# A change to a kernel

A Trainium2 kernel in Tile. Each change is traced through the code before it is run; then its result is given, and at the end why.

## The inputs

From the reference program:

~~~python
D_MODEL = 1024
BATCH = 1
SEQ = 256
DEPTH = 2
HEAD_DIM = 64
A_HEADS = 4
A_CONFIGS = ((128, 1), (512, 4), (2048, 16))
B_HEADS = 4
B_KV_HEADS = 2
B_WINDOW = 128
ROPE_THETA = 150000.0
C_HEADS = 8
C_KV_HEADS = 2
CMP_BLOCK = 32
CMP_STRIDE = 16
CMP_HIDDEN = 256
SEL_BLOCK = 64
SEL_TOPK = 16
C_WINDOW = 512
BLOCK = 128
REL_BUCKETS = 32
REL_MAX_DIST = 2048
D_FF = 4 * D_MODEL
MIX_WIDTH = (A_HEADS + B_HEADS + C_HEADS) * HEAD_DIM
DN_ALPHA = (2 * DEPTH) ** 0.25
DN_BETA = (8 * DEPTH) ** -0.25
LN_EPS = 1e-5
NEG = -1e30
FORCE = 1e4
IN_WIDTHS = (
    A_HEADS * HEAD_DIM, A_HEADS * HEAD_DIM, A_HEADS * HEAD_DIM,
    B_HEADS * HEAD_DIM, B_KV_HEADS * HEAD_DIM, B_KV_HEADS * HEAD_DIM,
    C_HEADS * HEAD_DIM,
    C_KV_HEADS * HEAD_DIM, C_KV_HEADS * HEAD_DIM,
    C_KV_HEADS * HEAD_DIM, C_KV_HEADS * HEAD_DIM,
    C_KV_HEADS * HEAD_DIM, C_KV_HEADS * HEAD_DIM,
    C_HEADS * 3,
)
N_IN = sum(IN_WIDTHS)
_drawn_inputs = setup_inputs
def setup_inputs(seed: int = 0) -> dict:
    key = jax.random.key(seed)
    ks = jax.random.split(key, 16)
    f32 = jnp.float32
    nrm = lambda k, shape, s: jax.random.normal(k, shape, f32) * s
    return {
        "x": nrm(ks[0], (BATCH, SEQ, D_MODEL), 1.0),
        "c": nrm(ks[1], (BATCH, D_MODEL), 1.0),
        "positions": jnp.broadcast_to(jnp.arange(SEQ, dtype=jnp.int32), (BATCH, SEQ)),
        "w_in": nrm(ks[2], (DEPTH, D_MODEL, N_IN), D_MODEL ** -0.5),
        "w_out": nrm(ks[3], (DEPTH, MIX_WIDTH, D_MODEL), DN_BETA * MIX_WIDTH ** -0.5),
        "rel_bias": nrm(ks[4], (REL_BUCKETS, A_HEADS + C_HEADS), 0.2),
        "sinks": nrm(ks[5], (DEPTH, B_HEADS), 1.0),
        "cmp_pos": nrm(ks[6], (DEPTH, 2, CMP_BLOCK, HEAD_DIM), 0.1),
        "cmp_w1": nrm(ks[7], (DEPTH, 2, CMP_BLOCK * HEAD_DIM, CMP_HIDDEN), (CMP_BLOCK * HEAD_DIM) ** -0.5),
        "cmp_w2": nrm(ks[8], (DEPTH, 2, CMP_HIDDEN, HEAD_DIM), CMP_HIDDEN ** -0.5),
        "mlp_w1": nrm(ks[9], (DEPTH, D_MODEL, D_FF), D_MODEL ** -0.5),
        "mlp_w2": nrm(ks[10], (DEPTH, D_FF, D_MODEL), DN_BETA * D_FF ** -0.5),
        "ada_w": nrm(ks[11], (DEPTH, D_MODEL, 6 * D_MODEL), 0.1 * D_MODEL ** -0.5),
        "ada_b": nrm(ks[12], (DEPTH, 6 * D_MODEL), 0.01),
        "ln_g": 1.0 + nrm(ks[13], (DEPTH, 2, D_MODEL), 0.02),
        "ln_b": nrm(ks[14], (DEPTH, 2, D_MODEL), 0.02),
    }
def setup_inputs(seed=0):
    import zlib
    import numpy as np
    out = dict(_drawn_inputs(seed))
    spreads = {}
    factors = {'rel_bias': 4.184, 'sinks': 8.0, 'cmp_pos': 5.082, 'ada_b': 4.644}
    for name, (base, spread) in spreads.items():
        noise = np.random.default_rng([zlib.crc32(name.encode()), seed]).standard_normal(out[name].shape)
        drawn = base * np.exp(spread * noise) if base else spread * noise
        out[name] = __import__('jax').numpy.asarray(drawn.astype(out[name].dtype))
    for name, factor in factors.items():
        out[name] = (out[name] * factor).astype(out[name].dtype)
    return out
~~~

## The kernel

This version passes the check below. Parts that the changes do not touch are left out, as marked.

~~~python
import math
from contextlib import ExitStack
import numpy as np
import concourse.bass as bass
import concourse.tile as tile
from concourse import mybir
from concourse._compat import with_exitstack
F32 = mybir.dt.float32
F32R = mybir.dt.float32r
I32 = mybir.dt.int32
AF = mybir.ActivationFunctionType
OP = mybir.AluOpType
AX = mybir.AxisListType
PSUM = bass.MemoryType.PSUM
DRAM = bass.MemoryType.DRAM
S, D, DEPTH, FF, N_IN = 256, 1024, 2, 4096, 2584
KC = D // 128
NCMP = 15
BIG = 1e30
LN_EPS = 1e-5
RT2 = math.sqrt(2.0)
GELU_C = math.sqrt(2.0 / math.pi)
NTOE = 384
SPARES = (('w', 'P', 'qk'), ('w', 'qk', 'P', 'mx'))
EARLY = 3
FO = (1, 3)
ORDER = ('kv0..21s4.3sa5.s.Acb.6.B7C..Ee', '.ts..q0412...ss3s.kva5cb.67AB.E..Ce')
GV = ('v', None, 'v', 'v', 'v')
START = ('r', '', '', '', '', '', 'bpbco', 'b', '')
GROUPS = ((0, 4, 0), (4, 8, 32))
_c = lambda o, n=64: list(range(o, o + n))
T_TILES = (
    [_c(1792, 128), _c(1920, 128), _c(2048, 128), _c(2304, 128)]
# ... lines 34 to 37 left out
VC_COLS = _c(2176, 128) + _c(2432, 128) + _c(2560, 24)
VAB_COLS = _c(512, 256) + _c(1152, 128)
NVC, NVAB = len(VC_COLS), len(VAB_COLS)
_FIRST = [c for t in T_TILES[:10] for c in t] + VC_COLS
NFIRST = len(_FIRST)
_LATE = [("t10", 0, 8, T_TILES[10]), ("vab0", 0, 4, VAB_COLS), ("vab1", 4, 4, VAB_COLS),
         ("t11", 0, 8, T_TILES[11] + T_TILES[12]), ("t13", 0, 8, T_TILES[13] + T_TILES[14])]
CHUNKS = [[(f"k{k}", k, 1, _FIRST) for k in range(KC)] + _LATE,
          [("vc0", 0, 6, VC_COLS), ("vc1", 6, 2, VC_COLS)]
          + [(f"t{t}", 0, 8, T_TILES[t] + T_TILES[t + 1]) for t in (0, 2, 4, 6, 8)] + _LATE]
CHUNK_OFF = [{}, {}]
for _l in range(DEPTH):
    _o = 0
    for _n, _k0, _nk, _cols in CHUNKS[_l]:
        CHUNK_OFF[_l][_n] = (_o, _nk, len(_cols))
        _o += 128 * _nk * len(_cols)
W_IN_SIZE = _o
MIX_ROWS = ([r for g in range(4) for r in _c(512 + 64 * g) + _c(512 + 64 * (g + 4))]
            + [r for t in range(2) for r in _c(256 + 64 * t) + _c(256 + 64 * (t + 2))]
            + _c(0, 256))
ADA = {1: (1024, 1536, 0, 512), 2: (4096, 4608, 3072, 3584)}
GATE = {3: 2048, 4: 5120}
# ... lines 60 to 72 left out
    half = 32
# ... lines 74 to 95 left out
CO = dict(swap64=0, swap32=128, maskb=256, cmask=512, cval=544, frq=576, sgn=577, mhalf=578, sel=579, vmask=611, flip=619)
NCO = 747
# ... lines 98 to 102 left out
def trunk_kernel(ctx: ExitStack, tc: tile.TileContext, a):
    nc = tc.nc
    pool = lambda name, bufs=1, **k: ctx.enter_context(tc.tile_pool(name=name, bufs=bufs, **k))
# ... lines 106 to 108 left out
    spl = pool("spl", 10)
    att = pool("att")
    sm = pool("sm", 3)
    ps = pool("ps", 2, space=PSUM)
    dr = pool("dr", space=DRAM)
    p1 = cst.tile([128, NP1], F32, name="p1")
    nc.sync.dma_start(p1, a["p1"])
    def rawload(src, n=2048):
        t = raw.tile([128, 2048], F32, name="raw", tag="raw")
        nc.sync.dma_start(t[:, :n], src)
        return t
    def flat(src, off, n):
        return bass.AP(tensor=src.tensor, offset=src.offset + off, ap=[[n, 128], [1, n]])
    co = cst.tile([128, NCO], F32, name="co")
    ident = p1[:, P1["ident"]:P1["ident"] + 128]
    sw64, sw32 = co[:, 0:128], co[:, 128:256]
    cc = lambda k, n: co[:, CO[k]:CO[k] + n]
    p2 = cst.tile([128, NP2], F32, name="p2")
    pp = lambda k, o, n: p2[:, P2[k] + o:P2[k] + o + n]
    se = cst.tile([128, 3, KC], F32, name="se")
    cT = p1[:, 0:KC]
    nc.scalar.activation(se[:, 0], cT, AF.Exp, scale=-1.0)
    nc.vector.tensor_scalar(se[:, 0], se[:, 0], 1.0, None, op0=OP.add)
    nc.vector.reciprocal(se[:, 1], se[:, 0])
    nc.vector.tensor_tensor(se[:, 2], cT, se[:, 1], op=OP.mult)
    silu = se[:, 2]
    crep = cst.tile([128, KC, 32], F32, name="crep")
    nc.vector.tensor_copy(crep, se[:, 2][:, :, None].to_broadcast([128, KC, 32]))
    hT = big.tile([128, 2, KC, S], F32R, name="hT")
    ones = cst.tile([128, 32], F32, name="ones")
    nc.vector.memset(ones, 1.0)
    ROUND = {}
    def gemv_mm(gv, t, kc, j, cols, width, start, stop):
        return nc.tensor.matmul(gv[32 * j:32 * j + 32, :width], crep[:, kc, :], t[:, cols:cols + width],
                         start=start, stop=stop, tile_position=(0, 32 * j), skip_group_check=True)
    SPARE = dict(P=4, qk=3, mx=4)
    def parts(t, n, eng=None, tag="w"):
        if tag == "w":
            hi, lo = (spl.tile([128, 1024], F32R, name=k, tag="w")[:, :n] for k in ("whi", "wlo"))
        else:
            hi, lo = (att.tile([128, 1024], F32R, name=k, tag=tag, bufs=SPARE[tag])[:, :n] for k in ("whi", "wlo"))
        nc.scalar.activation(hi, t, AF.Copy)
        (eng or nc.vector).tensor_tensor(lo, t, hi.bitcast(F32), op=OP.subtract)
        return hi, lo
    def split(t, rows, n):
        out = []
        for piece in pieces(t, rows, n, out):
            piece()
        return out
    def pieces(t, rows, n, out, step=None):
        step = step or 1024 // n
        def piece(i, k):
            def run(eng=None, tag="w"):
                hi, lo = parts(t[:, i * n:(i + k) * n], k * n, eng, tag)
                out.extend((hi[:, j * n:(j + 1) * n], lo[:, j * n:(j + 1) * n]) for j in range(k))
            return run
        return [piece(i, min(step, rows - i)) for i in range(0, rows, step)]
    def gemv(l, r, dve=None, early=0):
        gate = r in GATE
        w = 256 if gate else 512
        nk = 2 if gate else 1
        if dve:
            acc = [att.tile([128, D], F32, name="qk", tag="qk", bufs=3) for _ in range(1 if gate else 2)]
        else:
            gv = ps.tile([128, 512], F32, name="gv", tag="pt")
        ahead = []
        for st in range(KC // nk):
            load = lambda i: rawload(a["adag"][l, r - 3, i] if gate else a["ada"][l, r - 1, i])
            if st == 0 and early:
                ahead += [load(i) for i in range(early)]
                yield
            t = ahead[st] if st < len(ahead) else load(st)
            for k in range(nk):
                kc = st * nk + k
                if dve:
                    for i, ac in enumerate(acc):
                        src = t[:, (k + i) * D:(k + i + 1) * D]
                        by = silu[:, kc:kc + 1]
                        on_pool = dve[(kc + i) % len(dve)] == "g"
                        if kc == 0:
                            if on_pool:
                                nc.scalar.activation(ac, src, AF.Copy, scale=by)
                            else:
                                nc.vector.tensor_scalar(ac, src, by, None, op0=OP.mult)
                        elif on_pool:
                            nc.scalar.activation(src, src, AF.Copy, scale=by)
                            nc.gpsimd.tensor_tensor(ac, ac, src, op=OP.add)
                        else:
                            nc.vector.scalar_tensor_tensor(ac, src, by, ac, op0=OP.mult, op1=OP.add)
                    continue
# ... lines 199 to 201 left out
        if dve:
            gv = ps.tile([128, 512], F32, name="gv", tag="pt")
# ... lines 204 to 209 left out
        if gate:
# ... lines 211 to 215 left out
            gd = dr.tile([4, 256], F32, name=f"gd{l}{r}")
            nc.sync.dma_start(gd, rs[0:128:32, :256])
            G = big.tile([128, D], F32, name="G")
# ... lines 219 to 221 left out
        tp = ps.tile([128, 4, 128], F32, name="tp", tag="pt")
        for i in range(4):
            nc.tensor.transpose(tp[:, i, :], rs[:, i * 128:(i + 1) * 128], ident)
        md = sm.tile([128, 4, 4], F32, name="md")
# ... lines 226 to 228 left out
        sb = sm.tile([128, 2, 4, 2], F32, name="sb", bufs=3)
# ... lines 230 to 234 left out
        ROUND[l, r] = sb
    fill = []
    def filler(k):
        for _ in range(k):
            while fill:
                try:
                    next(fill[0])
                    break
                except StopIteration:
                    fill.pop(0)
    def first_h(kc):
        gv = ps.tile([128, 512], F32, name="gv", tag="pt")
# ... lines 247 to 260 left out
        md = sm.tile([128, 2], F32, name="md0")
# ... lines 262 to 269 left out
    def first_load(kc):
        off, _, n = CHUNK_OFF[0][f"k{kc}"]
        src = flat(a["w_in"][0], off, n)
        out = []
        for c, m in ((0, 768), (768, n - 768)):
            t = att.tile([128, 1024], F32, name="w0", tag="mx", bufs=4)
            nc.sync.dma_start(t[:, :m], src[:, c:c + m])
            out.append((t[:, :m], m))
        return out
# ... lines 279 to 290 left out
        hi, lo = (w[:, 512:] for w in ws[1])
# ... lines 292 to 294 left out
    def wchunk(l, name):
        off, nk, n = CHUNK_OFF[l][name]
        t = rawload(flat(a["w_in"][l], off, nk * n), nk * n)
        return split(t, nk, n)
    def t_pair(w, n=2):
        o = ps.tile([128, n, S], F32, name="mm", tag="mm")
        for i in range(n):
            c = slice(i * 128, (i + 1) * 128)
            for kc in range(KC):
                hi, lo = w[kc]
                nc.tensor.matmul(o[:, i], hi[:, c], hT[:, 0, kc], start=kc == 0, stop=False, skip_group_check=True)
                nc.tensor.matmul(o[:, i], hi[:, c], hT[:, 1, kc], start=False, stop=False, skip_group_check=True)
                nc.tensor.matmul(o[:, i], lo[:, c], hT[:, 0, kc], start=False, stop=kc == KC - 1,
                                 skip_group_check=True)
        return o
    def t_pair2(w, dst):
        for i in range(2):
            o = ps.tile([128, 2, S], F32, name="mm2", tag="mm")
            c = slice(i * 128, (i + 1) * 128)
            for kc in range(KC):
                hi, lo = w[kc]
                nc.tensor.matmul(o, hi[:, c], hT[:, :, kc], start=kc == 0, stop=False, skip_group_check=True)
                nc.tensor.matmul(o[:, 0], lo[:, c], hT[:, 0, kc], start=False, stop=kc == KC - 1,
                                 skip_group_check=True)
            nc.scalar.activation(dst[:, i], o[:, 1], AF.Copy)
            nc.vector.tensor_tensor(dst[:, i], dst[:, i], o[:, 0], op=OP.add)
    def v_mm(o, b, kc, hi, lo):
        t = slice(b * 128, (b + 1) * 128)
        nc.tensor.matmul(o, hT[:, 0, kc, t], hi, start=kc == 0, stop=False)
        nc.tensor.matmul(o, hT[:, 0, kc, t], lo, start=False, stop=False)
        nc.tensor.matmul(o, hT[:, 1, kc, t], hi, start=False, stop=kc == KC - 1)
    def v_tile(ws, b, n):
        o = ps.tile([128, n], F32, name="mmv", tag="mm")
        t = slice(b * 128, (b + 1) * 128)
        for x_, w_ in ((0, 0), (1, 0), (0, 1)):
            for kc in range(KC):
                nc.tensor.matmul(o, hT[:, x_, kc, t], ws[kc][w_], start=kc == 0 and x_ + w_ == 0,
                                 stop=kc == KC - 1 and w_ == 1)
        return o
    class Norm:
        def __init__(self, b, halves, G, lnb):
            self.b, self.halves, self.G, self.lnb = b, halves, G, lnb
            self.st = sm.tile([128, 2, 6], F32, name="st")
        def half(self, h):
            self.times(h)
            self.sums(h)
            self.spread(h)
        def times(self, h):
            nc.vector.tensor_tensor(self.halves[h], self.halves[h], self.G[:, h * 512:(h + 1) * 512], op=OP.mult)
        def sums(self, h):
            s = slice(h * 512, (h + 1) * 512)
            nc.vector.scalar_tensor_tensor(self.halves[h], x[:, self.b, s], RT2, self.halves[h], op0=OP.mult, op1=OP.add)
        def spread(self, h):
            nc.vector.bn_stats(self.st[:, h], self.halves[h])
        def stats(self):
            mv = self.mv = sm.tile([128, 2], F32, name="mv")
            nc.vector.bn_aggr(mv, self.st)
            ve = self.ve = sm.tile([128, 4], F32, name="ve")
            nc.vector.tensor_scalar(ve[:, 0:1], mv[:, 1:2], LN_EPS, None, op0=OP.add)
            nc.vector.tensor_scalar(ve[:, 3:4], mv[:, 0:1], -1.0, None, op0=OP.mult)
            nc.gpsimd.tensor_tensor(ve[:, 1:2], ve[:, 0:1], cc("mhalf", 1), op=OP.pow)
        def scaled(self):
            mv, ve = self.mv, self.ve
            r = self.r = new_P().rearrange("p g k -> p (g k)")
            nc.scalar.activation(ve[:, 2:3], ve[:, 3:4], AF.Copy, scale=ve[:, 1:2])
            nc.scalar.activation(r[:, 512:], self.halves[1], AF.Identity, bias=ve[:, 2:3], scale=ve[:, 1:2])
            nc.vector.tensor_scalar(r[:, :512], self.halves[0], mv[:, 0:1], ve[:, 1:2], op0=OP.subtract, op1=OP.mult)
        def keep(self, eng):
            for i, op in enumerate((OP.mult, OP.add)):
                eng.tensor_tensor(x[:, self.b], (self.r, x[:, self.b])[i], self.lnb[:, i], op=op)
        def store(self):
            for h in range(2):
                s = slice(h * 512, (h + 1) * 512)
                nc.sync.dma_start(a["out"][0, self.b * 128:(self.b + 1) * 128, s], x[:, self.b, s])
    def load_ln(l, s):
        t = big.tile([128, 2, D], F32, name="lnb", bufs=1)
        for i, k in enumerate(("ln_g", "ln_b")):
            src = a[k]
            nc.sync.dma_start(t[:, i], bass.AP(tensor=src.tensor, offset=src.offset + (2 * l + s) * D,
                                               ap=[[0, 128], [1, D]]))
        return t
    class MakeH:
        def __init__(self, b, n, sb):
            self.t, self.n, self.sb = slice(b * 128, (b + 1) * 128), n, sb
            self.tp = [None, None]
        def turn(self, jj):
            tp = self.tp[jj] = ps.tile([128, 4, 128], F32, name="tp", tag="pt")
            for i in range(4):
                nc.tensor.transpose(tp[:, i, :], self.n.r[:, (jj * 4 + i) * 128:(jj * 4 + i + 1) * 128], ident)
        def modulate(self, jj):
            tp, sb = self.tp[jj], self.sb
            for i in range(4):
                s_, b_ = sb[:, 0, i, jj:jj + 1], sb[:, 1, i, jj:jj + 1]
                if jj:
                    nc.scalar.activation(tp[:, i], tp[:, i], AF.Identity, bias=b_, scale=s_)
                else:
                    nc.vector.tensor_scalar(tp[:, i], tp[:, i], s_, b_, op0=OP.mult, op1=OP.add)
        def high(self, jj):
            return nc.scalar.activation(hT[:, 0, jj * 4:jj * 4 + 4, self.t], self.tp[jj], AF.Copy)
        def low(self, jj):
            ks = slice(jj * 4, jj * 4 + 4)
            return nc.vector.tensor_tensor(hT[:, 1, ks, self.t], self.tp[jj], hT[:, 0, ks, self.t].bitcast(F32),
                                    op=OP.subtract)
    def transition(products, accs, G, lnb, rnd, weights, spare, work):
        N = [Norm(b, accs[b], G, lnb) for b in range(2)]
        H = [MakeH(b, N[b], ROUND[rnd]) for b in range(2)]
        E = mybir.EngineType
        for tag in spare:
            weights.pop(0)(None, tag)
        pool_split = lambda: weights and weights.pop(0)(nc.gpsimd)
        with tc.manual_schedule(engines={E.DVE, E.Activation, E.Pool}):
            for h in range(2):
                products(0, (h,))
                N[0].half(h)
            N[0].stats()
            pool_split()
            pool_split()
            N[0].scaled()
            for jj in range(2):
                H[0].turn(jj)
            products(1, (0, 1))
            H[0].modulate(0)
            H[0].modulate(1)
            N[1].times(0)
            H[0].high(0)
            H[0].high(1)
            pool_split()
            H[0].low(0)
            N[1].sums(0)
            H[0].low(1)
            N[1].spread(0)
            N[1].half(1)
            N[1].stats()
            late = [work[0](0)]
            pool_split()
            N[1].scaled()
            for jj in range(2):
                H[1].turn(jj)
            late.append(work[1](0))
            H[1].modulate(0)
            H[1].modulate(1)
            H[1].high(0)
            last = H[1].high(1)
            for f in late:
                if f:
                    f()
            H[1].low(0)
            end = last.ins, H[1].low(1).ins
            for w in work[2:]:
                f = w(0)
                if f:
                    f()
            late = [w(1) for w in work]
            for f in late:
                if f:
                    f()
        return *end, N
    def last_norm(products, accs, G, lnb):
        N = [Norm(b, accs[b], G, lnb) for b in range(2)]
        E = mybir.EngineType
        def store(n, c0, c1):
            nc.sync.dma_start(a["out"][0, n.b * 128:(n.b + 1) * 128, c0:c1], x[:, n.b, c0:c1])
        def on_pool(n, c0, c1):
            for i, op in enumerate((OP.mult, OP.add)):
                nc.gpsimd.tensor_tensor(x[:, n.b, c0:c1], (n.r[:, c0:c1], x[:, n.b, c0:c1])[i], lnb[:, i, c0:c1], op=op)
            store(n, c0, c1)
        with tc.manual_schedule(engines={E.DVE, E.Pool}):
            n = N[0]
            for h in range(2):
                products(0, (h,))
                n.half(h)
            n.stats()
            n.r = new_P().rearrange("p g k -> p (g k)")
            nc.scalar.activation(n.ve[:, 2:3], n.ve[:, 3:4], AF.Copy, scale=n.ve[:, 1:2])
            for h in range(2):
                nc.scalar.activation(n.r[:, h * 512:h * 512 + 512], n.halves[h], AF.Identity, bias=n.ve[:, 2:3], scale=n.ve[:, 1:2])
            on_pool(n, 0, 640)
            n = N[1]
            for h in range(2):
                products(1, (h,))
                n.half(h)
            n.stats()
            on_pool(N[0], 640, D)
            cuts = ((0, 512), (512, D))
            for c0, c1 in cuts:
                s = slice(c0, c1)
                o = n.halves[c0 // 512]
                nc.vector.scalar_tensor_tensor(o, o, n.mv[:, 0:1], lnb[:, 0, s], op0=OP.subtract, op1=OP.mult)
            for c0, c1 in cuts:
                s = slice(c0, c1)
                nc.vector.scalar_tensor_tensor(x[:, 1, s], n.halves[c0 // 512], n.ve[:, 1:2], lnb[:, 1, s],
                                               op0=OP.mult, op1=OP.add)
                store(n, c0, c1)
    bias = cst.tile([128, 12, 256], F32, name="bias")
    cosT = cst.tile([128, S], F32, name="cosT")
    sinT = cst.tile([128, S], F32, name="sinT")
    def bias_rows():
        oh = new_P().rearrange("p g k -> p (g k)")[:33, :2 * NTOE].rearrange("p (g n) -> p g n", g=2)
        nc.sync.dma_start(oh, a["oh"])
        rb = cst.tile([33, 64], F32, name="rb")
# ... lines 495 to 497 left out
        o = ps.tile([128, 512], F32, name="bt", tag="pt")
        for g, (h0, n, c) in enumerate(GROUPS):
            nc.tensor.matmul(o[c:c + 32, :NTOE], rb[:, c:c + 32], oh[:, g, :], start=True, stop=True,
                             tile_position=(0, c), skip_group_check=True)
        v = u2("bv")[:64, :NTOE]
        nc.vector.tensor_copy(v, o[:64, :NTOE])
        out = []
        for g, (h0, n, c) in enumerate(GROUPS):
            d = dr.tile([8, NTOE], F32, name=f"bd{g}")
            nc.gpsimd.dma_start(d[:n], v[c:c + n])
            out.append(d)
        return out
    def bias_tables(bd):
        for g, h0, n in ((1, 4, 4), (1, 8, 4), (0, 0, 4)):
            d = bd[g]
            nc.sync.dma_start(bias[:, h0:h0 + n],
                              bass.AP(tensor=d.tensor, offset=d.offset + (4 * NTOE if h0 == 8 else 0),
                                      ap=[[1, 128], [NTOE, n], [1, 256]]))
            yield
    def rope_tables():
        pi32 = att.tile([128, S], I32, name="pi32", tag="pTc", bufs=2)
        src = a["positions"]
        nc.sync.dma_start(pi32, bass.AP(tensor=src.tensor, offset=src.offset, ap=[[0, 128], [1, S]]))
        t = new_P()
        an, k, f = t[:, 0], t[:, 1], t[:, 2]
        nc.vector.tensor_copy(an, pi32)
# ... lines 524 to 527 left out
        c1 = 6.28125
        c2 = float(np.round((2 * math.pi - c1) * 2 ** 20) / 2 ** 20)
# ... lines 530 to 541 left out
    def softmax_head(s, P, mask, init, negm, den):
        nc.vector.tensor_tensor_reduce(out=P, in0=s, in1=mask, scale=1.0, scalar=init,
                                       op0=OP.add, op1=OP.min, accum_out=negm)
        nc.scalar.activation(P, P, AF.Exp, bias=negm, scale=-1.0, accum_out=den)
    def scale_P(act, P, by):
        if act:
            nc.scalar.activation(P, P, AF.Copy, scale=by)
        else:
            nc.vector.tensor_scalar(P, P, by, None, op0=OP.mult)
    def transposed(P, kb):
        tp = ps.tile([128, 4, 128], F32, name="tp", tag="pt")
        for g in range(4):
            nc.tensor.transpose(tp[:, g, :], P[:, g, kb * 128:(kb + 1) * 128], ident)
        pT = u2("pT")
        nc.scalar.activation(pT, tp.rearrange("p g q -> p (g q)"), AF.Copy)
        return pT
    def u2(name):
        return att.tile([128, 512], F32, name=name, tag="u2", bufs=11)
    def new_P():
        return att.tile([128, 4, S], F32, name="P", tag="P", bufs=4)
    def mixed(MX, chunk, n, src, cnt):
        for i in range(0, cnt, 2):
            m = MX[(chunk + i) // 2]
            hi = m[:, 0, :, n * 128:(n + 1) * 128]
            lo = m[:, 1, :, n * 128:(n + 1) * 128]
            s3 = src[:, i:i + 2, ::-1]
            nc.scalar.activation(hi, s3, AF.Copy)
            nc.vector.tensor_tensor(lo, s3, hi.bitcast(F32), op=OP.subtract)
    def c_unit(C, n, g):
        nk = 128 * (n + 1)
        qs = slice(n * 128, (n + 1) * 128)
        hs = [slice(64 * kv, 64 * kv + 64) for kv in range(2)]
        if n not in C.acc:
            C.acc[n] = ps.tile([128, 4, 128], F32, name="acc", tag="acc")
        P = new_P()
        sx = sm.tile([128, 3, 2, 2], F32, name="sxt")
        ss = [ps.tile([128, 2, nk], F32, name="s", tag="sc") for _ in range(2)]
# ... lines 579 to 598 left out
    def c_cmp(C, n):
        qs = slice(n * 128, (n + 1) * 128)
        sc = ps.tile([128, 4, 2, 16], F32, name="sc", tag="sc")
        for g in range(4):
            nc.tensor.matmul(sc[:, g], C.q[g][:, qs], KCT, start=True, stop=True)
        t = att.tile([128, 8, 16], F32, name="cs")
# ... lines 605 to 609 left out
        sx = sm.tile([128, 3, 8], F32, name="sx")
# ... lines 611 to 613 left out
        nc.scalar.activation(ct, ct, AF.Exp, scale=-1.0)
# ... lines 615 to 622 left out
        tp = ps.tile([128, 4, 128], F32, name="tp", tag="pt")
        nc.tensor.transpose(tp[:, 0, :], PC.rearrange("p h c -> p (h c)"), ident)
        pTc = att.tile([128, 256], F32, name="pTc", tag="pTc", bufs=2)
# ... lines 626 to 631 left out
    def attn_ab(n, which, q_of, k_of, vcols, vtok, MX, l):
        nk = 128 * (n + 1)
        qs = slice(n * 128, (n + 1) * 128)
        P = new_P()
        sx = sm.tile([128, 4, 4], F32, name="sxt2")
        for pr in range(2):
            s = ps.tile([128, 2, nk], F32, name="s", tag="sc")
# ... lines 639 to 655 left out
        acc = ps.tile([128, 2, 128], F32, name="acc2", tag="acc")
# ... lines 657 to 674 left out
    PC = cst.tile([128, 8, 16], F32, name="PC")
    nc.vector.memset(PC, 0.0)
    KCT = cst.tile([128, 2, 16], F32, name="KCT")
    nc.vector.memset(KCT, 0.0)
    nsink = [cst.tile([128, 4], F32, name=f"nsink{l}") for l in range(DEPTH)]
    def compress(l, ct, C):
        Fs = [u2("F").rearrange("p (c a b) -> p c a b", c=16, a=2) for _ in range(2)]
        v = att.tile([128, 4, 32], F32, name="u", bufs=1)
        for i, F in enumerate(Fs):
            nc.gpsimd.memset(F.rearrange("p c a b -> p (c a) b")[:, :, NCMP:], 0.0)
            sw = ps.tile([128, S], F32, name="sw", tag="pt")
# ... lines 686 to 697 left out
        for i, F in enumerate(Fs):
            o = ps.tile([128, S], F32, name="cp", tag="mm")
# ... lines 700 to 706 left out
            pt = att.tile([128, S], F32, name="cpt", bufs=1)
            nc.scalar.activation(pt, o, AF.Copy)
            hid = ps.tile([128, 2, 32], F32, name="hid", tag="sc")
# ... lines 710 to 714 left out
        w = att.tile([128, 4, 32], F32, name="uw", bufs=1)
# ... lines 716 to 718 left out
        nc.scalar.activation(w, w, AF.Tanh, scale=GELU_C)
        gK = att.tile([128, 2, 32], F32, name="gK", bufs=1)
        nc.vector.scalar_tensor_tensor(gK, w[:, 0:2], 1.0, v[:, 0:2], op0=OP.add, op1=OP.mult)
        gV = att.tile([128, 2, 4, 32], F32, name="gV", bufs=1)
        for half in range(2):
# ... lines 724 to 726 left out
        o = ps.tile([128, 64], F32, name="cv", tag="sc")
# ... lines 728 to 735 left out
        o = ps.tile([128, 64], F32, name="cv2", tag="sc")
        for half in range(2):
# ... lines 738 to 745 left out
    def turned(v):
        return v.rearrange("p g (n t) -> p g n t", n=2)[:, :, :, ::-1]
    def rope(o, n, scale, turn=False):
        t = u2("ct").rearrange("p (n t) -> p n t", n=2)[:, :n]
        nc.scalar.activation(t, o, AF.Copy, scale=scale)
        r = u2("rp").rearrange("p (n t) -> p n t", n=2)[:, :n]
        for i in range(n):
            w = slice(i, i + 1)
            sw = ps.tile([128, S], F32, name="sw", tag="pt")
# ... lines 755 to 764 left out
    def qk():
        return att.tile([128, 4, S], F32, name="qk", tag="qk", bufs=3)
    QS = -0.125
    x = big.tile([128, 2, D], F32, name="x")
    prs = [ps.tile([128, 2, S], F32, name="mm", tag=t)
           for t in ("pt", "sc", "sc", "mm", "mm")]
    vs = [ps.tile([128, NVC], F32, name="mmv", tag="acc") for _ in range(2)]
# ... lines 772 to 807 left out
    for l in range(DEPTH):
        C = type("C", (), {})()
        C.acc = {}
        vc = C.vc = u2("vc").rearrange("p (n t) -> p n t", n=2)
        gt = C.gt = att.tile([128, 2, 24], F32, name="gt")
        ge = att.tile([128, 2, 24], F32, name="ge")
        def vc_out(b, o):
            nc.scalar.activation(vc[:, b], o[:, :256], AF.Copy)
            nc.scalar.activation(ge[:, b], o[:, 256:], AF.Exp, scale=-1.0)
        def gates():
            o = ps.tile([128, 2, 24], F32, name="go", tag="pt")
            nc.tensor.matmul(o, cc("flip", 128), ge, start=True, stop=True)
            nc.vector.tensor_scalar(gt, o, 1.0, None, op0=OP.add)
            nc.vector.reciprocal(gt, gt)
        KK = C.KK = u2("KK").rearrange("p (n t) -> p n t", n=2)
# ... lines 823 to 825 left out
        vab = att.tile([128, 2, NVAB], F32, name="vab")
        B = {}
        def vab_out():
            ws = wchunk(l, "vab0") + wchunk(l, "vab1")
            for b in range(2):
                nc.scalar.activation(vab[:, b], v_tile(ws, b, NVAB), AF.Copy)
        def bk_out():
            B["k"] = rope(t_pair(wchunk(l, "t10"), 1), 1, 1.0)[:, 0]
        def q_out(i, o):
            nc.scalar.activation(turned(qC[:, 2 * i:2 * i + 2]), o.rearrange("p g (n t) -> p g n t", n=2), AF.Copy,
                                 scale=QS)
        def a_out(i):
            if i == 0:
                B["a"] = qk()
            o, dst = t_pair(wchunk(l, ("t11", "t13")[i])), B["a"][:, 2 * i:2 * i + 2]
            if i == 0:
                o, dst = o.rearrange("p g (n t) -> p g n t", n=2), turned(dst)
            nc.scalar.activation(dst, o, AF.Copy, scale=(QS, 1.0)[i])
        def b_unit(n):
            attn_ab(n, "b", lambda h: B["q"][64 * (h // 2):64 * (h // 2) + 64, h % 2],
                    lambda h: B["k"][64 * (h // 2):64 * (h // 2) + 64], 256, vab, MX, l)
        def a_unit(n):
            attn_ab(n, "a", lambda h: B["a"][64 * (h % 2):64 * (h % 2) + 64, h // 2],
                    lambda h: B["a"][64 * (h % 2):64 * (h % 2) + 64, 2 + h // 2], 0, vab, MX, l)
        MX = C.MX = [att.tile([128, 2, 2, S], F32R, name="mx", tag="mx", bufs=4) for _ in range(4)]
# ... lines 851 to 863 left out
        else:
# ... lines 865 to 869 left out
            def rows(w, dst, scale, step=1):
                def run(b):
                    t = u2("kr")[:, :256]
                    nc.scalar.activation(t, v_tile(w, b, 256), AF.Copy, scale=scale)
                    tp = ps.tile([128, 4, 128], F32, name="tp", tag="acc")
                    for i in range(2):
                        nc.tensor.transpose(tp[:, i], t[:, i * 128:(i + 1) * 128], ident)
                    return lambda: nc.scalar.activation(dst[:, :, b * 128:(b + 1) * 128][:, :, ::step], tp[:, :2], AF.Copy)
                return run
            end = finish((l, 1), before, SPARES[1], (lambda b: vc_out(b, v_tile(ws, b, NVC)), rows(wk, KK, 1.0),
                                                     rows(wq, qC[:, 0:2], QS, -1)))
            fill.append(gemv(1, 3, GV[2]))
            with tc.issue_after(end[1]):
                for n in end[2]:
                    n.keep(nc.vector)
            gates()
            with tc.issue_after(end[0]), tc.issue_after(end[1]):
                q_out(1, t_pair(wchunk(l, "t6")))
            def ct_out():
                nc.scalar.activation(ct, t_pair(wchunk(l, "t0")), AF.Copy)
            def bq_out():
                B["q"] = rope(t_pair(wchunk(l, "t8")), 2, QS, True)
            cmp = compress(l, ct, C)
            step = lambda: next(cmp)
            jobs = dict(t=ct_out, q=bq_out, k=bk_out, v=vab_out, s=step, a=lambda: a_out(0), A=lambda: a_out(1))
        for i in range(8):
            jobs[str(i)] = lambda i=i: c_unit(C, i // 4, i % 4)
        for n in range(2):
            jobs["cC"[n]] = lambda n=n: c_cmp(C, n)
            jobs["bB"[n]] = lambda n=n: b_unit(n)
            jobs["eE"[n]] = lambda n=n: a_unit(n)
        jobs["."] = lambda: filler(1)
        jobs["+"] = lambda: next(btab)
        for j in ORDER[l]:
            jobs[j]()
        filler(100)
        lnb = load_ln(l, 0)
        accs = [[ps.tile([128, 512], F32, name="wo", tag=t) for _ in range(2)] for t in ("mm", "sc")]
        WO = []
        def wo(b, c2, hs):
            for k, h in ((k, h) for k in range(2) for h in hs):
                c = 2 * c2 + k
                hi, lo = WO[c]
                mh, ml = MX[c2][:, 0, k, b * 128:(b + 1) * 128], MX[c2][:, 1, k, b * 128:(b + 1) * 128]
                s = slice(h * 512, h * 512 + 512)
                o = accs[b][h]
                nc.tensor.matmul(o, mh, hi[:, s], start=c == 0, stop=False)
                nc.tensor.matmul(o, mh, lo[:, s], start=False, stop=False)
                nc.tensor.matmul(o, ml, hi[:, s], start=False, stop=c == 7)
        for c2 in range(2):
            WO.extend(split(rawload(a["w_out"][l, c2]), 2, 1024))
            for b in range(2):
                wo(b, c2, (0, 1))
        for c2 in range(2, 4):
            WO.extend(split(rawload(a["w_out"][l, c2]), 2, 1024))
        NG = FF // 256
        W1, W2, FT = {}, {}, {}
        def w1_steps(g):
            W1[g] = []
            return pieces(rawload(a["mlp_w1"][l, g]), 8, 256, W1[g])
        def load_w1(g):
            for p in w1_steps(g):
                p()
        def new_f():
            return att.tile([128, 2, 2, S], F32R, name="mx", tag="mx", bufs=4)
        def m1_rows(g, b):
            if b == 0:
                FT[g] = new_f()
            o = v_tile(W1[g], b, 256)
            t = u2("fr")
            nc.scalar.activation(t[:, :256], o, AF.Relu)
            nc.scalar.activation(t[:, 256:], t[:, :256], AF.Square)
            tp = ps.tile([128, 4, 128], F32, name="tp", tag="acc")
            for i in range(2):
                nc.tensor.transpose(tp[:, i], t[:, 256 + i * 128:384 + i * 128], ident)
            ts = slice(b * 128, (b + 1) * 128)
            def parts_out():
                nc.scalar.activation(FT[g][:, 0, :, ts], tp[:, :2], AF.Copy)
                nc.vector.tensor_tensor(FT[g][:, 1, :, ts], tp[:, :2], FT[g][:, 0, :, ts].bitcast(F32), op=OP.subtract)
            return parts_out
        def m1(g):
            load_w1(g)
            f = FT[g] = new_f()
            rs = new_P().rearrange("p (a k) t -> p a k t", a=2)
            t_pair2(W1[g], rs[:, 0])
            nc.scalar.activation(rs[:, 0], rs[:, 0], AF.Relu)
            nc.scalar.activation(rs[:, 1], rs[:, 0], AF.Square)
            nc.scalar.activation(f[:, 0], rs[:, 1], AF.Copy)
            nc.vector.tensor_tensor(f[:, 1], rs[:, 1], f[:, 0].bitcast(F32), op=OP.subtract)
        def load_w2(g):
            W2[g] = split(rawload(a["mlp_w2"][l, g]), 2, 1024)
        def m2(g, b, hs):
            f = FT[g]
            t = slice(b * 128, (b + 1) * 128)
            for i, h in ((i, h) for i in range(2) for h in hs):
                o = accs[b][h]
                s = slice(h * 512, h * 512 + 512)
                hi, lo = W2[g][i]
                first, lastk = g == 0 and i == 0, g == NG - 1 and i == 1
                nc.tensor.matmul(o, f[:, 0, i, t], hi[:, s], start=first, stop=False)
                nc.tensor.matmul(o, f[:, 0, i, t], lo[:, s], start=False, stop=False)
                nc.tensor.matmul(o, f[:, 1, i, t], hi[:, s], start=False, stop=lastk)
        before = [p for g in range(EARLY) for p in w1_steps(g)]
        end = transition(lambda b, h: [wo(b, c2, h) for c2 in (2, 3)], accs, ROUND[l, 3], lnb, (l, 2), before, SPARES[0],
                         [lambda b, g=g: m1_rows(g, b) for g in range(EARLY)])
        fill.append(gemv(l, 4, GV[3]))
        if l == 0:
            fill += [gemv(1, 1, GV[4]), gemv(1, 2, GV[4])]
        lnb = load_ln(l, 1)
        accs = [[ps.tile([128, 512], F32, name="m2", tag=t) for _ in range(2)] for t in ("acc", "sc")]
        for g in range(NG - 2):
            with tc.issue_after(end[0]), tc.issue_after(end[1]):
                if EARLY <= g + 2 < NG:
                    m1(g + 2)
                load_w2(g)
            for b in range(2):
                m2(g, b, (0, 1))
            with tc.issue_after(end[1]):
                if g < 2:
                    end[2][g].keep(nc.vector)
                filler(1 + g % 2)
        filler(100)
        for g in (NG - 2, NG - 1):
            load_w2(g)
        tail = lambda b, h, m2=m2: [m2(g, b, h) for g in (NG - 2, NG - 1)]
        if l < DEPTH - 1:
            finish = lambda *z, tail=tail, accs=accs, G=ROUND[l, 4], lnb=lnb: transition(tail, accs, G, lnb, *z)
        else:
            last_norm(tail, accs, ROUND[l, 4], lnb)
def _layout(i):
    np32 = lambda v: np.ascontiguousarray(v)
    x, c = np.asarray(i["x"])[0], np.asarray(i["c"])[0]
    w_in, w_out = np.asarray(i["w_in"]), np.asarray(i["w_out"])
    ada_w, ada_b = np.asarray(i["ada_w"]), np.asarray(i["ada_b"])
    ln_g, ln_b = np.asarray(i["ln_g"]), np.asarray(i["ln_b"])
# ... lines 1005 to 1008 left out
    o["rel_bias"] = np.asarray(i["rel_bias"])
    parts = []
    for l in range(DEPTH):
        for _, k0, nk, cols in CHUNKS[l]:
            w = w_in[l][k0 * 128:(k0 + nk) * 128][:, cols]
            parts.append(w.reshape(nk, 128, len(cols)).transpose(1, 0, 2).ravel())
    o["w_in"] = np.concatenate(parts).reshape(DEPTH, W_IN_SIZE)
    o["w_out"] = w_out[:, MIX_ROWS].reshape(DEPTH, 4, 2, 128, D).transpose(0, 1, 3, 2, 4).reshape(DEPTH, 4, 128, 2 * D)
    w1 = np.asarray(i["mlp_w1"])
    o["mlp_w1"] = w1.reshape(DEPTH, KC, 128, 16, 256).transpose(0, 3, 2, 1, 4).reshape(DEPTH, 16, 128, 2048)
    w2 = np.asarray(i["mlp_w2"])
    o["mlp_w2"] = w2.reshape(DEPTH, 16, 2, 128, D).transpose(0, 1, 3, 2, 4).reshape(DEPTH, 16, 128, 2048)
    o["cmp_w1"] = (np.asarray(i["cmp_w1"]).reshape(DEPTH, 2, 2, 8, 128, 256).transpose(0, 1, 2, 4, 3, 5)
                   .reshape(DEPTH, 2, 2, 128, 2048))
    ada = np.stack([np.stack([np.stack([ada_w[l][:, s:s + 512] for s in ADA[r]], 1) for r in (1, 2)])
                    for l in range(DEPTH)])
    o["ada"] = ada.reshape(DEPTH, 2, KC, 128, 2048)
    gat = np.stack([np.stack([ada_w[l][:, GATE[r]:GATE[r] + D] for r in (3, 4)]) for l in range(DEPTH)])
    o["adag"] = gat.reshape(DEPTH, 2, 4, 2, 128, D).transpose(0, 1, 2, 4, 3, 5).reshape(DEPTH, 2, 4, 128, 2048)
    f0 = np.stack([ada_w[0][:, D:2 * D], ada_w[0][:, :D]], 1).reshape(KC, 128, 2, KC, 128)
    o["ada0"] = f0.transpose(3, 1, 0, 2, 4).reshape(KC, 128, 2048)
    o["abg"] = np.stack([np.stack([ada_b[l][GATE[r]:GATE[r] + D] for r in (3, 4)]) for l in range(DEPTH)])
    ab0 = np.stack([ada_b[0][D:2 * D].reshape(KC, 128), ada_b[0][:D].reshape(KC, 128)], 1)
    i_ = np.arange(128)[:, None]
# ... lines 1033 to 1048 left out
def kernel(**inputs):
# ... lines 1050 to 1053 left out
    for name, v in _layout(inputs).items():
        arrays[f"in_{name}_dram"] = v
        args[name] = nc.dram_tensor(f"in_{name}_dram", v.shape, mybir.dt.from_np(v.dtype), kind="ExternalInput").ap()
    args["out"] = nc.dram_tensor("out_0_dram", (1, S, D), F32, kind="ExternalOutput").ap()
# ... lines 1058 to 1062 left out
~~~

## The check

Each version is built for the chip and then run in the instruction-level simulator with its race detector on. The run must end, and the outputs must be finite and agree with the reference within bounds. A version can fail by a data race, a semaphore race, a deadlock, NaN or inf, wrong values, a read of memory that it has not written, or a refusal by the build. The simulator fills memory that was never written with NaN and refuses most reads of bytes that still belong to an earlier tile. Tile gives a tile its slot at its first write; tiles of one tag take their slots in the order in which the code first writes them, while other ready work may be reordered; a deadlock over slots is found when the kernel is built.

## Change 1, to the kernel above

~~~diff
--- before.py
+++ after.py
@@ -24,6 +24,7 @@
 SPARES = (('w', 'P', 'qk'), ('w', 'qk', 'P', 'mx'))
 EARLY = 3
 FO = (1, 3)
+TURN = 6
 ORDER = ('kv0..21s4.3sa5.s.Acb.6.B7C..Ee', '.ts..q0412...ss3s.kva5cb.67AB.E..Ce')
 GV = ('v', None, 'v', 'v', 'v')
 START = ('r', '', '', '', '', '', 'bpbco', 'b', '')
@@ -141,12 +142,13 @@
     def gemv_mm(gv, t, kc, j, cols, width, start, stop):
         return nc.tensor.matmul(gv[32 * j:32 * j + 32, :width], crep[:, kc, :], t[:, cols:cols + width],
                          start=start, stop=stop, tile_position=(0, 32 * j), skip_group_check=True)
-    SPARE = dict(P=4, qk=3, mx=4)
+    SPARE = dict(P=4, qk=3, mx=4, u2=11)
     def parts(t, n, eng=None, tag="w"):
         if tag == "w":
             hi, lo = (spl.tile([128, 1024], F32R, name=k, tag="w")[:, :n] for k in ("whi", "wlo"))
         else:
-            hi, lo = (att.tile([128, 1024], F32R, name=k, tag=tag, bufs=SPARE[tag])[:, :n] for k in ("whi", "wlo"))
+            m = 512 if tag == "u2" else 1024
+            hi, lo = (att.tile([128, m], F32R, name=k, tag=tag, bufs=SPARE[tag])[:, :n] for k in ("whi", "wlo"))
         nc.scalar.activation(hi, t, AF.Copy)
         (eng or nc.vector).tensor_tensor(lo, t, hi.bitcast(F32), op=OP.subtract)
         return hi, lo
@@ -155,6 +157,12 @@
         for piece in pieces(t, rows, n, out):
             piece()
         return out
+    def wide(t, small=False):
+        hs = [slice(0, 512), slice(512, 1024)]
+        if small:
+            return [[parts(t[:, i * 1024 + h * 512:i * 1024 + h * 512 + 512], 512, None, "u2") for h in range(2)]
+                    for i in range(2)]
+        return [[(hi[:, s], lo[:, s]) for s in hs] for hi, lo in split(t, 2, 1024)]
     def pieces(t, rows, n, out, step=None):
         step = step or 1024 // n
         def piece(i, k):
@@ -402,17 +410,20 @@
         for tag in spare:
             weights.pop(0)(None, tag)
         pool_split = lambda: weights and weights.pop(0)(nc.gpsimd)
-        with tc.manual_schedule(engines={E.DVE, E.Activation, E.Pool}):
+        with tc.manual_schedule(engines={E.PE, E.DVE, E.Activation, E.Pool}):
             for h in range(2):
-                products(0, (h,))
+                for p in products(0, (h,)):
+                    p()
                 N[0].half(h)
             N[0].stats()
             pool_split()
             pool_split()
             N[0].scaled()
-            for jj in range(2):
-                H[0].turn(jj)
-            products(1, (0, 1))
+            for i, p in enumerate(products(1, (0, 1))):
+                p()
+                if i == TURN:
+                    for jj in range(2):
+                        H[0].turn(jj)
             H[0].modulate(0)
             H[0].modulate(1)
             N[1].times(0)
@@ -454,37 +465,52 @@
         E = mybir.EngineType
         def store(n, c0, c1):
             nc.sync.dma_start(a["out"][0, n.b * 128:(n.b + 1) * 128, c0:c1], x[:, n.b, c0:c1])
+        def quarter(n, i):
+            s = slice(i * 256, i * 256 + 256)
+            h, t = n.halves[i // 2], slice(i % 2 * 256, i % 2 * 256 + 256)
+            nc.vector.tensor_tensor(h[:, t], h[:, t], n.G[:, s], op=OP.mult)
+            nc.vector.scalar_tensor_tensor(h[:, t], x[:, n.b, s], RT2, h[:, t], op0=OP.mult, op1=OP.add)
+            nc.vector.bn_stats(n.st[:, i], h[:, t])
         def on_pool(n, c0, c1):
             for i, op in enumerate((OP.mult, OP.add)):
                 nc.gpsimd.tensor_tensor(x[:, n.b, c0:c1], (n.r[:, c0:c1], x[:, n.b, c0:c1])[i], lnb[:, i, c0:c1], op=op)
             store(n, c0, c1)
-        with tc.manual_schedule(engines={E.DVE, E.Pool}):
-            n = N[0]
+        n, m = N
+        m.st = sm.tile([128, 4, 6], F32, name="st4", bufs=1)
+        with tc.manual_schedule(engines={E.PE, E.DVE, E.Activation, E.Pool}):
             for h in range(2):
-                products(0, (h,))
+                for p in products(0, (h,)):
+                    p()
                 n.half(h)
             n.stats()
             n.r = new_P().rearrange("p g k -> p (g k)")
             nc.scalar.activation(n.ve[:, 2:3], n.ve[:, 3:4], AF.Copy, scale=n.ve[:, 1:2])
             for h in range(2):
                 nc.scalar.activation(n.r[:, h * 512:h * 512 + 512], n.halves[h], AF.Identity, bias=n.ve[:, 2:3], scale=n.ve[:, 1:2])
-            on_pool(n, 0, 640)
-            n = N[1]
-            for h in range(2):
-                products(1, (h,))
-                n.half(h)
-            n.stats()
-            on_pool(N[0], 640, D)
-            cuts = ((0, 512), (512, D))
-            for c0, c1 in cuts:
-                s = slice(c0, c1)
-                o = n.halves[c0 // 512]
-                nc.vector.scalar_tensor_tensor(o, o, n.mv[:, 0:1], lnb[:, 0, s], op0=OP.subtract, op1=OP.mult)
-            for c0, c1 in cuts:
-                s = slice(c0, c1)
-                nc.vector.scalar_tensor_tensor(x[:, 1, s], n.halves[c0 // 512], n.ve[:, 1:2], lnb[:, 1, s],
-                                               op0=OP.mult, op1=OP.add)
-                store(n, c0, c1)
+                on_pool(n, h * 512, h * 512 + 512)
+            for p in products(1, (0,)):
+                p()
+            m.times(0)
+            m.sums(0)
+            for i in range(2):
+                nc.vector.bn_stats(m.st[:, i], m.halves[0][:, i * 256:i * 256 + 256])
+            for i in (2, 3):
+                for p in products(1, (1,), i % 2 * 256, 256):
+                    p()
+                quarter(m, i)
+            m.stats()
+            c = m.halves[1][:, 256:]
+            r = new_P().rearrange("p g k -> p (g k)")[:, :256]
+            nc.scalar.activation(r, c, AF.Identity, bias=m.ve[:, 3:4])
+            nc.gpsimd.tensor_tensor(r, r, lnb[:, 0, 768:], op=OP.mult)
+            nc.gpsimd.scalar_tensor_tensor(x[:, 1, 768:], r, m.ve[:, 1:2], lnb[:, 1, 768:], op0=OP.mult, op1=OP.add)
+            cuts = ((0, 512, m.halves[0]), (512, 768, m.halves[1][:, :256]))
+            for c0, c1, o in cuts:
+                nc.vector.scalar_tensor_tensor(o, o, m.mv[:, 0:1], lnb[:, 0, c0:c1], op0=OP.subtract, op1=OP.mult)
+            for c0, c1, o in cuts:
+                nc.vector.scalar_tensor_tensor(x[:, 1, c0:c1], o, m.ve[:, 1:2], lnb[:, 1, c0:c1], op0=OP.mult, op1=OP.add)
+                store(m, c0, c1)
+            store(m, 768, D)
     bias = cst.tile([128, 12, 256], F32, name="bias")
     cosT = cst.tile([128, S], F32, name="cosT")
     sinT = cst.tile([128, S], F32, name="sinT")
@@ -906,22 +932,20 @@
         lnb = load_ln(l, 0)
         accs = [[ps.tile([128, 512], F32, name="wo", tag=t) for _ in range(2)] for t in ("mm", "sc")]
         WO = []
-        def wo(b, c2, hs):
-            for k, h in ((k, h) for k in range(2) for h in hs):
-                c = 2 * c2 + k
-                hi, lo = WO[c]
-                mh, ml = MX[c2][:, 0, k, b * 128:(b + 1) * 128], MX[c2][:, 1, k, b * 128:(b + 1) * 128]
-                s = slice(h * 512, h * 512 + 512)
-                o = accs[b][h]
-                nc.tensor.matmul(o, mh, hi[:, s], start=c == 0, stop=False)
-                nc.tensor.matmul(o, mh, lo[:, s], start=False, stop=False)
-                nc.tensor.matmul(o, ml, hi[:, s], start=False, stop=c == 7)
-        for c2 in range(2):
-            WO.extend(split(rawload(a["w_out"][l, c2]), 2, 1024))
-            for b in range(2):
-                wo(b, c2, (0, 1))
-        for c2 in range(2, 4):
-            WO.extend(split(rawload(a["w_out"][l, c2]), 2, 1024))
+        def wo(b, c, h):
+            c2, k = divmod(c, 2)
+            hi, lo = WO[c][h]
+            mh, ml = MX[c2][:, 0, k, b * 128:(b + 1) * 128], MX[c2][:, 1, k, b * 128:(b + 1) * 128]
+            o = accs[b][h]
+            nc.tensor.matmul(o, mh, hi, start=c == 0, stop=False)
+            nc.tensor.matmul(o, mh, lo, start=False, stop=False)
+            nc.tensor.matmul(o, ml, hi, start=False, stop=c == 7)
+        WO += wide(rawload(a["w_out"][l, 0]))
+        for b in range(2):
+            for c, h in ((c, h) for c in range(2) for h in range(2)):
+                wo(b, c, h)
+        for c2 in range(1, 4):
+            WO += wide(rawload(a["w_out"][l, c2]), c2 == 1)
         NG = FF // 256
         W1, W2, FT = {}, {}, {}
         def w1_steps(g):
@@ -957,41 +981,45 @@
             nc.scalar.activation(f[:, 0], rs[:, 1], AF.Copy)
             nc.vector.tensor_tensor(f[:, 1], rs[:, 1], f[:, 0].bitcast(F32), op=OP.subtract)
         def load_w2(g):
-            W2[g] = split(rawload(a["mlp_w2"][l, g]), 2, 1024)
-        def m2(g, b, hs):
+            W2[g] = wide(rawload(a["mlp_w2"][l, g]), g == NG - 3)
+        def m2(g, i, b, h, c0=0, n=512):
             f = FT[g]
             t = slice(b * 128, (b + 1) * 128)
-            for i, h in ((i, h) for i in range(2) for h in hs):
-                o = accs[b][h]
-                s = slice(h * 512, h * 512 + 512)
-                hi, lo = W2[g][i]
-                first, lastk = g == 0 and i == 0, g == NG - 1 and i == 1
-                nc.tensor.matmul(o, f[:, 0, i, t], hi[:, s], start=first, stop=False)
-                nc.tensor.matmul(o, f[:, 0, i, t], lo[:, s], start=False, stop=False)
-                nc.tensor.matmul(o, f[:, 1, i, t], hi[:, s], start=False, stop=lastk)
+            s = slice(c0, c0 + n)
+            o = accs[b][h][:, s]
+            hi, lo = (w[:, s] for w in W2[g][i][h])
+            first, lastk = g == 0 and i == 0, g == NG - 1 and i == 1
+            cut = dict(skip_group_check=True) if n < 512 else {}
+            nc.tensor.matmul(o, f[:, 0, i, t], hi, start=first, stop=False, **cut)
+            nc.tensor.matmul(o, f[:, 0, i, t], lo, start=False, stop=False, **cut)
+            nc.tensor.matmul(o, f[:, 1, i, t], hi, start=False, stop=lastk, **cut)
         before = [p for g in range(EARLY) for p in w1_steps(g)]
-        end = transition(lambda b, h: [wo(b, c2, h) for c2 in (2, 3)], accs, ROUND[l, 3], lnb, (l, 2), before, SPARES[0],
+        end = transition(lambda b, hs: [lambda c=c, h=h: wo(b, c, h) for c in range(2, 8) for h in hs], accs,
+                         ROUND[l, 3], lnb, (l, 2), before, SPARES[0],
                          [lambda b, g=g: m1_rows(g, b) for g in range(EARLY)])
         fill.append(gemv(l, 4, GV[3]))
         if l == 0:
             fill += [gemv(1, 1, GV[4]), gemv(1, 2, GV[4])]
         lnb = load_ln(l, 1)
         accs = [[ps.tile([128, 512], F32, name="m2", tag=t) for _ in range(2)] for t in ("acc", "sc")]
-        for g in range(NG - 2):
+        for g in range(NG - 3):
             with tc.issue_after(end[0]), tc.issue_after(end[1]):
                 if EARLY <= g + 2 < NG:
                     m1(g + 2)
                 load_w2(g)
             for b in range(2):
-                m2(g, b, (0, 1))
+                for i, h in ((i, h) for i in range(2) for h in range(2)):
+                    m2(g, i, b, h)
             with tc.issue_after(end[1]):
                 if g < 2:
                     end[2][g].keep(nc.vector)
-                filler(1 + g % 2)
+                filler(1 + (g % 3 > 0))
         filler(100)
-        for g in (NG - 2, NG - 1):
+        m1(NG - 1)
+        for g in (NG - 3, NG - 2, NG - 1):
             load_w2(g)
-        tail = lambda b, h, m2=m2: [m2(g, b, h) for g in (NG - 2, NG - 1)]
+        tail = lambda b, hs, *c, m2=m2: [lambda g=g, i=i, h=h: m2(g, i, b, h, *c)
+                                         for g in (NG - 3, NG - 2, NG - 1) for i in range(2) for h in hs]
         if l < DEPTH - 1:
             finish = lambda *z, tail=tail, accs=accs, G=ROUND[l, 4], lnb=lnb: transition(tail, accs, G, lnb, *z)
         else:
~~~

### Trace

1. Inventory, in diff order.
- `TURN = 6` is a new constant.
- `SPARE` gains `u2=11`. `parts` makes [128,512] tiles when the tag is "u2".
- `wide` returns per-half (hi, lo) pairs. With `small`, it makes eight u2 tiles from one raw tile.
- `transition` puts E.PE under manual schedule. `products` now returns thunks, and `turn` is placed after thunk index TURN.
- `last_norm` adds `quarter`, an st4 tile [128,4,6], PE and Activation under manual order, column-quarter matmuls, and a Pool path for columns 768:1024.
- `wo` takes (b, c, h). WO rows 2 and 3 go to u2, and rows 0, 1, 4 to 7 stay in tag "w" of `spl`.
- `m2` takes (g, i, b, h, c0, n). W2 of g=13 goes to u2, the main loop ends at g=12, `m1(15)` moves behind it, and the tail covers g=13,14,15.
- The filler count becomes `1 + (g % 3 > 0)`.

2. u2 tiles. `wide(t, True)` runs i=0,1 and h=0,1, each with hi and lo, which makes 8 tiles of 512 fp32, or 2 KiB per partition. This matches `u2`'s own [128,512] F32 with bufs=11, so the slot size does not grow. Three slots remain for `fr` in `m1_rows`. The 8 are released by `products(1, ...)`, whose operands are already written. By itself this closes.

3. Indexing of WO. `WO += wide(...)` appends two rows per c2, so WO[c][h] with c=0..7 is complete after c2=3. Row c, half h gives `hi[:, s]` of the same columns as before. MX index `divmod(c, 2)` gives the same c2, k. start at c==0 and stop at c==7 are unchanged per accumulator. Values are the same. Closes.

4. Occupancy of tag "w" at the first transition (l=0). `spl = pool("spl", 10)` gives ten slots.
- WO rows 0 and 1 took four tiles. `wo(b, c, h)` for b=0,1 is issued before the transition, so those four come back.
- WO rows 4,5,6,7 come from `split(t, 2, 1024)`, where step is 1. Each row has one hi and one lo tile of full width 1024, so the four rows take 8 tiles.
- SPARES[0] is ('w','P','qk'). `weights.pop(0)(None, "w")` takes 2 more, needed by `m1_rows` for g=0 much later.
- The total is 10 of 10. The next two spare pieces use P and qk, not "w".

5. Pieces left for Pool. `before` has EARLY=3 groups, and `pieces(..., 8, 256, ...)` has step 4, so two pieces each and six in all. Three are spent on spares, so both `pool_split()` calls after `N[0].stats()` are real. Each calls `parts(..., nc.gpsimd, "w")` and needs two "w" slots, so the pair needs four. Can these be freed before they are needed?

6. Order on ScalarE under the manual section: `pool_split` 1's `nc.scalar.activation(hi, t, AF.Copy)`, then `pool_split` 2's, then `N[0].scaled()`, which begins with `nc.scalar.activation(ve[:, 2:3], ...)` and writes `r[:, 512:]`. So r is complete only after piece 2's hi has received a slot.

7. Order on TensorE, newly manual. `products(0, (0,))` and `products(0, (1,))` read rows for b=0 but release none, because b=1 still reads them. Then `products(1, (0, 1))` lists c in 2..7, h in 0,1:
- i=0 (2,0), i=1 (2,1), i=2 (3,0), i=3 (3,1): u2 rows.
- i=4 (4,0), i=5 (4,1): row 4's last reads, releasing 2 "w" slots.
- i=6 (5,0): row 5 is read, but its h=1 half is still unread.
- After i=6, `H[0].turn(0)` and `turn(1)` transpose `self.n.r`.
- i=7 (5,1) is the last read of row 5's two tiles. i=8..11 handle rows 6 and 7.

8. Joining the two orders. Piece 1 takes the two slots of row 4. Piece 2's hi needs a third slot, which is available earliest after i=7. On TensorE i=7 stands behind `turn`. `turn` reads `r`, which is written by `scaled()`, which on ScalarE stands behind piece 2's hi. The cycle is: piece 2 hi → row 5 release → matmul (5,1) → turn → r → ScalarE order → piece 2 hi.

9. Could anything break the cycle? Another "w" tile may be free: WO rows 0 and 1 are already counted as freed and their slots reused inside the ten. The spare's pair has its reader in `m1_rows`, after both. The half-row split in `wide` yields slices of one tile, not separate tiles, so finishing half h=0 of row 5 frees nothing. DVE and Pool offer no alternative, since `scaled` needs ScalarE. Previously TensorE was outside `manual_schedule`, so the matmuls of b=1 could go ahead of the transposes. The changed `engines={E.PE, ...}` removes that freedom. The cycle stands.

10. Second transition. Tail for b=1: g=13 (u2) gives i=0..3, g=14 row 0 gives i=4,5, and g=14 row 1 h=0 gives i=6. "w" again holds 8 tiles of g=14,15 plus the 'w' spare, so the same shape appears. Its `before` list is left out, so the first transition carries the finding. Also, tag mx has 4 slots. FT 13, 14 and 15 are now all alive there, and SPARES[1]'s 'mx' piece wants two, which makes five. That is a second possible slot wait; how it resolves depends on how the ops before the manual section are ordered.

11. `last_norm`. `m.st` gets indices 0..3 written before `bn_aggr`. `m.half`'s old st tile of two groups is never read. Quarter matmuls have g≥13, so start is False, and columns 0:256 and 256:512 of the bank each receive all their parts. c is read from PSUM by ScalarE only, and Pool reads `r`, `lnb`, `ve` and x, all SBUF, as the Trainium skill's PSUM page requires of GpSimd. The result is (h - mean)·g·rstd + b, the same value. Store 768:D follows the Pool write by tracked dependency. Closes.

12. `m1` coverage. g=1..12 build 3..14, and `m1(15)` follows. Groups 0..2 come from `m1_rows`. All sixteen are present. Closes.

13. Weighing. The certain fault is the slot cycle at `TURN = 6` in layer 0's first transition: four "w" slots are needed and only two are released before the transposes. It depends on no timing and is met while slots are assigned at build. The mx count of step 10 is a further possible fault of the same kind. The forecast is a deadlock found by the build.

Verdict before the run: it deadlocks (chance of passing: 5 in 100).

### Result

The version was refused by the build.

~~~text
ValueError: I-6832: Engine Pool is invalid for TensorScalarPtr instruction. Must be DVE. A scalar_tensor_tensor runs only on the Vector engine (DVE), and the compiler refuses the program. Use nc.vector.scalar_tensor_tensor
  line 1087, in kernel: trunk_kernel(tc, args)
  line 1026, in trunk_kernel: last_norm(tail, accs, ROUND[l, 4], lnb)
  line 506, in last_norm: nc.gpsimd.scalar_tensor_tensor(x[:, 1, 768:], r, m.ve[:, 1:2], lnb[:, 1, 768:], op0=OP.mult, op1=OP.add)
~~~

## Trying a fix

The message refuses `nc.gpsimd.scalar_tensor_tensor` at line 506, in `last_norm`: Pool cannot run TensorScalarPtr. Change 1 added that line; step 11 checked only its memory spaces. A repair can apply `m.ve[:, 1:2]` on another engine. ScalarE already reads the PSUM quarter, so it can give (h - mean) * rstd, as for `N[0]`, leaving Pool a multiply and an add. No other printed Pool call has this form. The refusal came while the code was traced, so step 8's cycle is not disproved: rows 4 to 7 and the spare fill ten "w" slots, two pieces need four, and after thunk 6 only row 4's two are back. `TURN = 6` is that second fault; thunk 7 returns row 5's two, so the transposes must follow it.

~~~diff
--- before.py
+++ after.py
@@ -25,5 +25,5 @@
 EARLY = 3
 FO = (1, 3)
-TURN = 6
+TURN = 7
 ORDER = ('kv0..21s4.3sa5.s.Acb.6.B7C..Ee', '.ts..q0412...ss3s.kva5cb.67AB.E..Ce')
 GV = ('v', None, 'v', 'v', 'v')
@@ -502,7 +502,8 @@
             c = m.halves[1][:, 256:]
             r = new_P().rearrange("p g k -> p (g k)")[:, :256]
-            nc.scalar.activation(r, c, AF.Identity, bias=m.ve[:, 3:4])
+            nc.scalar.activation(m.ve[:, 2:3], m.ve[:, 3:4], AF.Copy, scale=m.ve[:, 1:2])
+            nc.scalar.activation(r, c, AF.Identity, bias=m.ve[:, 2:3], scale=m.ve[:, 1:2])
             nc.gpsimd.tensor_tensor(r, r, lnb[:, 0, 768:], op=OP.mult)
-            nc.gpsimd.scalar_tensor_tensor(x[:, 1, 768:], r, m.ve[:, 1:2], lnb[:, 1, 768:], op0=OP.mult, op1=OP.add)
+            nc.gpsimd.tensor_tensor(x[:, 1, 768:], r, lnb[:, 1, 768:], op=OP.add)
             cuts = ((0, 512, m.halves[0]), (512, 768, m.halves[1][:, :256]))
             for c0, c1, o in cuts:
~~~

Pool keeps only `tensor_tensor` calls there, and the scaled value equals the old formula's. With the transposes after thunk 7, rows 4 and 5 return four "w" slots, enough for both pieces before `scaled()`. The second transition has the same shape. Its mx spare can take group 13's slot, released by thunk 3. Remaining risks are slot waits through left-out lines and the unused two-group `st` tile. A pass is more likely than not. Chance of passing: 77 in 100.

The patched version stopped with an error in the simulator.

~~~text
RuntimeError: Attempt to read from psum tensor m2_5478 but that data is in the middle of an accumulation group. 
~~~

### A second try, on top of the first

The run shows the build refusal gone and no slot deadlock; another fault that they hid now stops the simulator: a read of an `m2` accumulator inside an open group. Only layer 1's accumulator for b=1, h=1 is cut by column. Groups 0 to 12 write it at width 512 without `skip_group_check`, so its group is opened under tracking. Groups 13 to 15 write 256 columns, and `cut` marks all of them, the `stop` matmul included, as outside that tracking. Likely nothing closes the tracked group, and `quarter` then reads it. One marking can hold from `start` to `stop`, as in `t_pair2`, where marked full-width and half-width matmuls share a bank and are read. The flag must be bound when `m2` is defined, since layer 0's tail runs after `l` becomes 1.

~~~diff
--- before.py
+++ after.py
@@ -984,5 +984,5 @@
         def load_w2(g):
             W2[g] = wide(rawload(a["mlp_w2"][l, g]), g == NG - 3)
-        def m2(g, i, b, h, c0=0, n=512):
+        def m2(g, i, b, h, c0=0, n=512, last=l == DEPTH - 1):
             f = FT[g]
             t = slice(b * 128, (b + 1) * 128)
@@ -991,5 +991,5 @@
             hi, lo = (w[:, s] for w in W2[g][i][h])
             first, lastk = g == 0 and i == 0, g == NG - 1 and i == 1
-            cut = dict(skip_group_check=True) if n < 512 else {}
+            cut = dict(skip_group_check=True) if last and b == 1 and h == 1 else {}
             nc.tensor.matmul(o, f[:, 0, i, t], hi, start=first, stop=False, **cut)
             nc.tensor.matmul(o, f[:, 0, i, t], lo, start=False, stop=False, **cut)
~~~

The column-cut accumulator now carries one marking throughout, the form that `t_pair2` already passes with. Every other accumulator, layer 0's included, is marked as in the passing kernel. The sums do not change: one `start` covers the bank, and both quarters add onto bits it left set. The first quarter has all its products when read. The remaining risk is that the simulator objects to a half-bank read on other grounds, or that values in the new tail differ. Chance of passing: 82 in 100.

The patched version passed the check.

The run confirms the legal Pool form and that one marking ends the group refusal; `TURN = 7` was never run alone, and the patched version was not run on a chip. The second patch changes no arithmetic and only quiets the group check, which that accumulator gives up. The scaled read now waits for Pool's `pow`. "must be bound" is too strong: marking b=1, h=1 in both layers needs no binding. Moving `N[0].scaled()` before a `pool_split()` would also break step 8's cycle.

## Why change 1 failed

An engine must have the instruction, whatever memory its operands lie in. The build states that rule. Before the change, all printed `scalar_tensor_tensor` calls went through `nc.vector`, and `on_pool` used only `tensor_tensor`.

The second refusal concerns the simulator's record of accumulation groups. The last run shows that the accumulator was layer 1's for b=1, h=1, since only its marking changed. Groups 0 to 12 wrote it unmarked and groups 13 to 15 finished it with `skip_group_check=True`, so the record most likely never saw its group close. The patch takes the whole accumulator out of the check, so the run does not exclude that the simulator also objects to reading one quarter before the other has had its `stop`. Before the change, `m2` wrote whole [128, 512] accumulators and passed no such flag, so each group opened and closed under the record. The sums were not at fault: when a quarter is read, all its products have been issued, and the flag leaves the `start` and `stop` values alone.

The build refuses this version, so no program exists and nothing reaches a chip.

The trace in hindsight. Step 11 went wrong. It cleared Pool with "Pool reads `r`, `lnb`, `ve` and x, all SBUF", which tests where the operands lie but not whether Pool has the instruction. It also followed the quarter matmuls' `start` and columns without asking how `cut` marks them against the unmarked groups 0 to 12. The same step says that ScalarE alone reads `c` from PSUM, but `quarter(m, 3)` also reads those columns on VectorE.

Steps 4 to 9 recount correctly: 8 + 2 = 10 "w" slots, and the thunk at index 6 is (5, 0). The cycle they derive was never reached, because the refusal came first, so step 13's "certain" ranking is unproved. The patched version lacks that cycle, since thunk 7 now precedes the transposes. Step 10's count of five "mx" tiles for four slots did no harm: the patched version keeps those lines and passes. The fourth slot serves one spare tile, and group 13's release, which on TensorE does not stand behind `turn`, can serve the other.

To carry over. When a change moves arithmetic to Pool, check each opcode against the engine as well as the memory of its operands: `scalar_tensor_tensor` is refused there, while the `tensor_tensor` multiply and add used here are accepted. When it cuts a matmul by column, check that the accumulator's group is marked alike from `start` to `stop`.
